# A change to a kernel

A Trainium2 kernel in raw Bass. Each change is traced through the code before it is run; then its result is given, and at the end why.

## The inputs

From the reference program:

~~~python
D_MODEL = 1024
BATCH = 1
SEQ = 1024
DEPTH = 1
DEC_BATCH = 8
DEC_SEQ = 4
PAST_LEN = 8192
PAGE_SIZE = 128
H_A = 4
HD_A = 128
D_A = H_A * HD_A
CONV_W = 4
GDN_CHUNK = 64
H_B = 4
DH_B = 64
D_B = H_B * DH_B
SGU_CHUNK = 128
H_C = 4
N_C = 64
D_C = H_C * N_C
RANK_W = 64
RANK_A = 64
RANK_G = 128
D_MIX = D_A + D_B + D_C
AB_SPLITS = (D_A, D_A, D_A, D_A, H_A, H_A, D_B, D_B)
C_SPLITS = (D_C, D_C, D_C, RANK_W, RANK_A, RANK_G)
C_OFF = sum(AB_SPLITS)
N_C_IN = sum(C_SPLITS)
N_IN = C_OFF + N_C_IN
N_GROUPS = 4
EXPERTS_PER_GROUP = 4
N_EXPERTS = N_GROUPS * EXPERTS_PER_GROUP
TOP_K_IN_GROUP = 2
D_FF_E = 512
NORM_EPS = 1e-6
LN_EPS = 1e-5
GN_EPS = 64e-5
kernel_name = "hymba_style_gdn_sgu_rwkv7_hmoe_step"
~~~

The reference program's inputs, by name, type and shape:

~~~text
x_prompt: float32 [1, 1024, 1024]
x_sample: float32 [8, 4, 1024]
state_gdn: float32 [1, 8, 4, 128, 128]
state_gdn_conv: float32 [1, 8, 3, 1536]
state_rwkv: float32 [1, 8, 4, 64, 64]
state_rwkv_shift: float32 [1, 8, 1024]
norm_mix: float32 [1, 1024]
norm_ffn: float32 [1, 1024]
norm_final: float32 [1024]
w_in: float32 [1, 1024, 3592]
gdn_conv_w: float32 [1, 4, 1536]
gdn_a_log: float32 [1, 4]
gdn_dt_bias: float32 [1, 4]
gdn_norm_w: float32 [1, 128]
sgu_ln_w: float32 [1, 256]
sgu_ln_b: float32 [1, 256]
sgu_w: float32 [1, 4, 128, 128]
sgu_b: float32 [1, 4, 128]
rwkv_mu: float32 [1, 1024]
rwkv_w0: float32 [1, 256]
rwkv_w_up: float32 [1, 64, 256]
rwkv_a0: float32 [1, 256]
rwkv_a_up: float32 [1, 64, 256]
rwkv_g_up: float32 [1, 128, 256]
rwkv_k_k: float32 [1, 256]
rwkv_k_a: float32 [1, 256]
rwkv_r_k: float32 [1, 4, 64]
rwkv_ln_w: float32 [1, 256]
rwkv_ln_b: float32 [1, 256]
w_out: float32 [1, 1024, 1024]
router_group_w: float32 [1, 1024, 4]
router_group_b: float32 [1, 4]
router_expert_w: float32 [1, 1024, 16]
router_expert_b: float32 [1, 16]
expert_w_gate: float32 [1, 16, 1024, 512]
expert_w_up: float32 [1, 16, 1024, 512]
expert_w_down: float32 [1, 16, 512, 1024]
~~~

## The kernel

This version passes the check below. Parts that the changes do not touch are left out, as marked.

~~~python
from contextlib import ExitStack
import math
import numpy as np
import concourse.bass as bass
from concourse import mybir
ds = bass.ds
F32 = mybir.dt.float32
U32 = mybir.dt.uint32
I32 = mybir.dt.int32
ALU = mybir.AluOpType
ACT = mybir.ActivationFunctionType
AX_X = mybir.AxisListType.X
P = 128
D = 1024
KD = D // P
SEQ = 1024
NT = SEQ // P
NB, TB = 8, 4
NS = NB * TB
NTOK = SEQ + NS
NEXT = NTOK + NB
TILES = NT + 1
CH = 352
H = 4
HA = 128
HC = 64
CW = 4
DA, DB, DC = H * HA, H * HC, H * HC
# ... lines 29 to 36 left out
ROWS = {}
_at = 0
for _n, _r in (("norm_mix", 8), ("norm_ffn", 8), ("gdn_conv_w", 48), ("rwkv_mu", 8), ("rwkv_w0", 2), ("rwkv_a0", 2),
               ("rwkv_k_k", 2), ("rwkv_k_a", 2), ("rwkv_r_k", 2), ("rwkv_ln_w", 2), ("rwkv_ln_b", 2),
               ("gdn_norm_w", 1)):
# ... lines 42 to 48 stand in the diff
FIN_SEMS = "w x0 x1 x2 x3 x4 x5 x6 x7 x8 ones rstd y out".split()
GATE_PE = {"columns": 1, "transposes": 2, "sums": 3, "rows": 4}
GATE_ACT = {"columns": 1, "exps": 2, "decays": 3, "rows": 4}
# ... lines 52 to 57 stand in the diff
ROUND = 1.5 * 2.0 ** 23
NE, NG, EPG, FF = 16, 4, 4, 512
# ... lines 60 to 66 left out
    def sb(self, name, *shape, dt=F32):
        return self.stack.enter_context(self.nc.sbuf_tensor(name, list(shape), dt))
def bc(ap, axis, n):
    u = ap.unsqueeze(axis)
    shape = list(u.shape)
    shape[axis] = n
    return u.to_broadcast(shape)
# ... lines 74 to 86 left out
def make_masks(pool, m, s):
# ... lines 88 to 127 left out
    g.nop().then_inc(s.masks, 1)
def build(nc, A, O, debug=None):
    with ExitStack() as root:
        root.enter_context(nc.allow_non_contiguous_dma(reason="small transposed parameters and state rows"))
        def sems(prefix, names):
            return Names(**{n: root.enter_context(nc.semaphore(prefix + n)) for n in names})
        s = Names(**{n: nc.alloc_semaphore(name="s_" + n) for n in SEMS})
        ps = root.enter_context(nc.psum_tensor("ps", [P, 8, 512], F32))
        C = Ctx(nc, root)
        m = Names()
        m.ident, m.ones, m.causal, m.blk64 = (C.sb(n, P, P) for n in ("ident", "ones", "causal", "blk64"))
# ... lines 139 to 142 left out
        vecs = C.sb("vecs", P, NROWS)
        m.omka = C.sb("one_minus_ka", P, 2)
# ... lines 145 to 152 left out
        Q = Ctx(nc, persist)
# ... lines 154 to 159 left out
        def vec(name, i=0, n=1):
            a = ROWS[name][0] + i
            return vecs[:, a:a + n]
        pre = [Q.sb(f"pre_{u}", P, 3 + SEQ + NB * (3 + TB)) for u in range(2)]
        kk = [pre[c][:, 0:NTOK] for c in range(2)]
        def place(name, off, *shape):
            with ExitStack() as area:
                if off:
                    area.enter_context(nc.sbuf_tensor("below_" + name, [P, off], F32))
                return area.enter_context(nc.sbuf_tensor(name, list(shape), F32))
        LATE = 14592
        vbn = place("vbn", 0, P, 2, NTOK)
        m.sguS = place("sgu_wT_sample", 2112, NS, H, NS)
# ... lines 173 to 176 left out
        hT = place("hT", 4032, P, KD, NEXT)
# ... lines 178 to 199 left out
        near_inv = {x: nc.dram_tensor(f"near_inverse_rows_{x}", [P, 32, 32], F32, kind="Internal").ap() for x in "AC"}
        gc_rows = nc.dram_tensor("log_decay_rows", [NT * H, P], F32, kind="Internal").ap()
        gc_sample = nc.dram_tensor("sample_log_decay_rows", [H, NS], F32, kind="Internal").ap()
        order = ["v0", "v1", "u0", "u1"] + [f"q{j}" for j in range(12)] + ["c2", "c3", "tails", "c6", "c7", "c0"] \
# ... lines 204 to 206 left out
        at = {b: n for n, b in enumerate(order)}
        weighted = [b for b in order if b[0] in "vuqcz"]
        base = {"v": COL_U + DB, "u": COL_U, "q": 0, "c": COL_C, "z": 3 * DA}
        rows = lambda i: P if i < NT else NS
# ... lines 211 to 213 left out
        rowtab = stage[0:NROWS, 0:P]
        cs_in = stage[0:NB * 3, 640:640 + 3 * DA]
        hp_in = stage[0:NB, 2176:2176 + D]
        x = [stage[:, 3200 + i * D:3200 + (i + 1) * D] for i in range(NT)] + [zg[:, 1, 0:D]]
        junk = zg[:, 0, 0:D]
        dg = [bb[:, 0, u * P:u * P + P] for u in range(2)]
        sguw = lw[:, 0, 0:H * P].rearrange("p (h n) -> p h n", h=H)
        last_rows = lw[0:1 + NB, 1, 0:D]
# ... lines 222 to 232 left out
        tails_rows = vbf[0:3 + NB * 3, 0:3 * DA]
# ... lines 234 to 240 stand in the diff
            u = at[b] % 2
# ... lines 242 to 250 stand in the diff
                def load_x(i):
                    src = A["x_prompt"][0, i * P:i * P + P, :] if i < NT else A["x_sample"].rearrange("b t d -> (b t) d")
                    sp.dma_start(x[i][0:rows(i), :], src).then_inc(x_in[i], 16)
# ... lines 254 to 259 left out
                load_w(0)
# ... lines 261 to 267 stand in the diff
                        (sgb[0:64, :, :], A["sgu_b"][0].rearrange("(c x) t -> x c t", x=2)[0].partition_broadcast(64)),
# ... lines 269 to 272 left out
                    sp.dma_start(dst, src).then_inc(s.small, 16)
                sp.wait_ge(s.wgz, 1)
                sp.dma_start(wg[:, :, 0:2 * H], A["w_in"][0, :, COL_GATE:COL_U].rearrange("(k p) c -> p k c", p=P)).then_inc(s.small, 16)
                def decays_in():
                    sp.wait_ge(s.gate_act, GATE_ACT["rows"])
                    sp.dma_start(gc_rows, gcr[:]).then_inc(s.gco, 16)
                    sp.dma_start(gc_sample, gcs[:]).then_inc(s.gco, 16)
                    sp.wait_ge(s.gco, 32)
                    for r in BLOCKS:
                        sp.dma_start(decA[r], gc_rows[:, r].partition_broadcast(32)).then_inc(s.decay_in, 16)
                def to_instances(x, n, rows, inv):
                    sp.wait_ge(s.near_rows, n)
                    sp.dma_start(near[x], rows[:]).then_inc(s.near_out, 16)
# ... lines 286 to 288 left out
                def norms_by_head(n):
                    sp.wait_ge(s.rs, n + 1)
                    sp.dma_start(norm_rows[n], acc[n][0:P:32, :]).then_inc(s.rs_out, 16)
                    sp.wait_ge(s.rs_out, 16 * (n + 1))
                    sp.wait_ge(s.rs_in, 16 * H * n)
                    for i in range(H):
                        sp.dma_start(spread[n][i], norm_rows[n, i].partition_broadcast(P)).then_inc(s.rs_in, 16)
                for j in range(2, len(weighted)):
                    b = weighted[j]
                    sp.wait_ge(s.pj, at[weighted[j - 2]] + 1)
# ... lines 299 to 307 left out
                    if b == "z0":
                        sp.wait_ge(s.invA, 1)
                        sp.dma_start(near_inv["A"], invA[:]).then_inc(s.near_out, 16)
# ... lines 311 to 313 left out
                    if b == "z2":
                        sp.wait_ge(s.invC, 1)
                        sp.dma_start(near_inv["C"], invC[:]).then_inc(s.near_out, 16)
# ... lines 317 to 319 left out
            def _(pool):
                make_ident(pool, m, s)
                pool.memset(wg[:], 0.0).then_inc(s.wgz, 1)
                make_masks(pool, m, s)
                for b in range(NB):
                    for h in range(H):
                        pool.dma_start(m.sguS[TB * b:TB * b + TB, h, TB * b:TB * b + TB],
                                       A["sgu_w"][0, h, 0:TB, 0:TB].rearrange("t s -> s t")).then_inc(s.samp_w, 16)
                pool.wait_ge(s.samp_w, 16 * NB * H)
                pool.tensor_tensor(m.sguS[:], m.sguS[:], bc(m.causal4[:], 1, H), ALU.mult).then_inc(s.sguS, 1)
                pool.wait_ge(s.shc, 2)
                pool.dma_start(O["shift_prompt"].rearrange("o b d -> (o b) d"), last_rows[0:1, :]).then_inc(s.shift_out, 16)
                pool.dma_start(O["shift_sample"].rearrange("o b d -> (o b) d"), last_rows[1:1 + NB, :]).then_inc(s.shift_out, 16)
# ... lines 333 to 345 left out
                pool.wait_ge(s.ev, at["tails"] + 1)
                pool.dma_start(O["gdn_conv_prompt"][0, 0], tails_rows[0:3, :]).then_inc(s.out_c, 16)
                pool.dma_start(O["gdn_conv_sample"].rearrange("o b j c -> (o b j) c"), tails_rows[3:27, :]).then_inc(s.out_c, 16)
                pool.wait_ge(s.shift_out, 32)
# ... lines 350 to 357 left out
            def _(pe):
                def scaled_tile(i):
                    n, b = rows(i), 4 + 2 * (i % 2)
                    pe.wait_ge(s.dg, i + 1)
                    if i >= 2:
                        pe.wait_ge(s.hT, i - 1)
                    for k in range(KD):
                        last = pe.matmul(ps[:, b + k // 4, (k % 4) * P:(k % 4) * P + n], x[i][0:n, k * P:k * P + P], dg[i % 2][0:n, 0:n],
                                         start=True, stop=True)
                    last.then_inc(s.xT, 1)
                def begin(b):
                    j = weighted.index(b)
                    pe.wait_ge(w_in[j % 2], 16 * (j // 2 + 1))
                    if at[b] >= 2:
                        pe.wait_ge(s.ev, at[b] - 1)
# ... lines 373 to 396 left out
                def last_tokens(half):
                    for k in range(4):
                        last = pe.transpose(ps[0:1 + NB, 7, k * P:k * P + P], hT[:, 4 * half + k, SEQ - 1:NTOK:TB], m.ident[:])
                    last.then_inc(s.shT, 1)
# ... lines 401 to 407 left out
                def mix(i):
                    t0, k, n = batches[i]
                    pe.wait_ge(s.vn, i + 1)
                    if i == 2:
                        pe.wait_ge(s.sguS, 1)
                    if i >= 1:
                        pe.wait_ge(s.vout, i)
                    w = sguT if n == P else m.sguS
                    for j in range(k):
                        for h in range(H):
                            last = pe.matmul(ps[64 * (h % 2):64 * (h % 2) + 64, 6 + j // 2, (j % 2) * 256 + (h // 2) * P:(j % 2) * 256 + (h // 2) * P + n],
# ... lines 419 to 427 stand in the diff
                chunk("v0", 0)
                for i in range(4, 7):
                    scaled_tile(i)
                pe.wait_ge(s.hT, 6)
                chunk("v0", 1)
# ... lines 433 to 439 stand in the diff
                    last = pe.transpose(ps[:, 3, 288 + NB * k:288 + NB * k + NB], hp_in[:, k * P:k * P + P], m.ident[0:NB, 0:NB])
                last.then_inc(s.setupT, 1)
                pe.wait_ge(s.hT, TILES)
# ... lines 443 to 449 stand in the diff
                last_tokens(0)
                columns("u0")
                pe.wait_ge(s.sgTd, 1)
                pe.wait_ge(s.shc, 1)
                pe.wait_ge(s.ev, at["v1"] + 1)
# ... lines 455 to 460 left out
                values(2)
# ... lines 462 to 468 stand in the diff
                            pe.matmul(ps[NS * c:NS * c + NS, 6, 0:256], wg[:, k, :], hT[:, k, 256 * c:256 * c + 256], start=(k == 0), stop=(k == KD - 1))
                    for k in range(KD):
                        last = pe.matmul(ps[0:NS, 6, 256:256 + NS], wg[:, k, :], hT[:, k, SEQ:NTOK], start=(k == 0), stop=(k == KD - 1))
# ... lines 472 to 488 left out
                for j in range(1, 12):
                    columns(f"q{j}", lambda c: log_decay_sums() if (j, c) == (10, 0) else log_decay_rows() if (j, c) == (11, 0) else None)
                    if j == 3:
                        pe.wait_ge(s.vc, 3)
                        pe.wait_ge(s.shc, 2)
# ... lines 494 to 504 left out
                def part(n, *cs):
                    def parts():
                        if n == 0 and cs[0] == 0:
                            pe.wait_ge(s.gate_act, GATE_ACT["rows"])
# ... lines 509 to 541 left out
                pe.wait_ge(s.ev, at["tails"] - 1)
# ... lines 543 to 550 left out
                for j, (wt, lo, hi, blk, c0) in enumerate((
                        (lora, 0, 64, 6, 0), (lora, 0, 64, 6, 1), (lora, 64, 128, 6, 0), (lora, 64, 128, 6, 1),
                        (gup, 0, 128, 7, 0), (gup, 0, 128, 7, 1))):
                    pe.wait_ge(s.ev, at[f"l{j}"] - 1)
# ... lines 555 to 561 left out
                def columns_z3(c):
                    if c == 0:
                        begin("z3")
                        pe.wait_ge(s.ev, at["z2"] + 1)
                    if c == 2:
                        pe.wait_ge(s.zte, 1)
                    for k in range(KD):
                        last = pe.matmul(ps[:, (4, 5, 4)[c], 0:CH], wbuf[weighted.index("z3") % 2][:, k, :], hT[:, k, c * CH:c * CH + CH],
                                         start=(k == 0), stop=(k == KD - 1))
                    last.then_inc(s.zt, 1)
# ... lines 572 to 588 stand in the diff
                    act.wait_ge(x_in[i], 16)
                    act.activation(junk[0:n, :], x[i][0:n, :], ACT.Square, accum_out=ssq[0:n, i, 0:1])
                    act.drain()
                    act.activation(ssq[0:n, i, 1:2], ssq[0:n, i, 0:1], ACT.Ln, scale=1.0 / D, bias=NORM_EPS)
                    act.drain()
                    act.activation(ssq[0:n, i, 0:1], ssq[0:n, i, 1:2], ACT.Exp, scale=-0.5).then_inc(s.rstd, 1)
                def out(b, dst, f, bias=0.0):
                    act.wait_ge(s.pj, at[b] + 1)
                    act.activation(dst.rearrange("p (a n) -> p a n", n=CH), pbank(b)[:, :, 0:CH], f, bias=bias).then_inc(s.ev, 1)
                def out_conv(j):
                    b, u = f"q{j}", j % 2
                    act.wait_ge(s.pj, at[b] + 1)
                    if j == 0:
                        act.wait_ge(s.vec, 1)
                    if j >= 2:
                        act.wait_ge(s.conv, j - 1)
                    act.activation(pre[u][:, 3:3 + 2 * CH].rearrange("p (a n) -> p a n", n=CH), pbank(b)[:, 0:2, 0:CH], ACT.Copy)
# ... lines 606 to 609 left out
                def out_shift(j):
                    b, n = f"c{j}", shift_order.index(j)
                    buf, bufS = shift[n % 2], shiftS[n % 2][:]
                    act.wait_ge(s.pj, at[b] + 1)
# ... lines 614 to 620 left out
                def squares(n):
                    act.wait_ge(s.shift_out, 32)
# ... lines 623 to 627 left out
                def square(c):
                    act.wait_ge(s.kr, c + 1)
                    act.wait_ge(s.rs_out, 32)
# ... lines 631 to 655 left out
                for j in range(12):
# ... lines 657 to 684 left out
                    if j == 10:
                        act.wait_ge(s.gate_pe, GATE_PE["rows"])
# ... lines 687 to 700 left out
                act.wait_ge(s.pj, at["tails"] + 1)
# ... lines 702 to 718 left out
                act.wait_ge(s.pj, at["l5"] + 1)
# ... lines 720 to 733 left out
                prompt.act_first(act)
# ... lines 735 to 740 left out
                prompt.act_tiles(act, out_z3)
                prompt.act_last(act)
            @block.vector
            def _(dve):
                for u in range(2):
                    dve.memset(pre[u][:, 0:3], 0.0)
# ... lines 747 to 756 stand in the diff
                    if i >= 2:
                        dve.wait_ge(s.xT, i - 1)
                    dve.tensor_scalar(dg[i % 2][0:n, 0:n], m.ident[0:n, 0:n], ssq[0:n, i, 0:1], None, ALU.mult).then_inc(s.dg, 1)
                def channels(i):
                    n, b = rows(i), 4 + 2 * (i % 2)
                    dve.wait_ge(s.xT, i + 1)
                    dve.tensor_tensor(hT[:, :, tokens(i):tokens(i) + n], ps[:, b:b + 2, :].rearrange("p a (k n) -> p (a k) n", n=P)[:, :, 0:n],
# ... lines 764 to 769 stand in the diff
                    channels(i)
# ... lines 771 to 776 stand in the diff
                dve.wait_ge(s.sgT, 1)
                dve.tensor_tensor(sguT[:], ps[:, 6, :].rearrange("p (h t) -> p h t", h=H), bc(m.causal[:], 1, H), ALU.mult).then_inc(s.sgTd, 1)
                def last_tokens(half):
                    dve.wait_ge(s.shT, half + 1)
                    dve.tensor_copy(last_rows[:, half * 512:half * 512 + 512], ps[0:1 + NB, 7, :]).then_inc(s.shc, 1)
# ... lines 782 to 787 left out
                def centre(i):
                    t0, k, n = batches[i]
                    src = ps[0:n, 6:8, :].rearrange("p a (h d) -> p (a h) d", d=HC)[:, 0:k * H, :]
# ... lines 791 to 796 left out
                    dve.tensor_tensor(c3, src, bc(mu, 2, HC), ALU.subtract).then_inc(s.vc, 1)
# ... lines 798 to 811 left out
                def gate(i):
# ... lines 813 to 815 left out
                    for c in range(2):
                        o = tmp.rearrange("p t h d -> p (t h d)")[:, c * 512:c * 512 + k * n]
                        src = ps[:, 6:8, :].rearrange("p a (j c n) -> p (a j) c n", j=2, c=2)[:, 0:k, c, 0:n]
# ... lines 819 to 827 left out
                def conv(j):
                    u = j % 2
                    dve.wait_ge(s.ev, at[f"q{j}"] + 1)
# ... lines 831 to 846 left out
                def shifted(j):
                    buf, bufS = shift[shift_order.index(j) % 2], shiftS[shift_order.index(j) % 2][:]
                    dve.wait_ge(s.ev, at[f"c{j}"] + 1)
# ... lines 850 to 916 left out
                def early_decays(e):
# ... lines 918 to 920 left out
                    if e == 2:
                        dve.wait_ge(s.pj, at["tails"] + 1)
# ... lines 923 to 942 left out
                conv(0)
# ... lines 944 to 950 stand in the diff
                scale(2)
# ... lines 952 to 979 left out
                dve.wait_ge(s.ev, at["l3"] + 1)
                for c in range(2):
                    dve.scalar_tensor_tensor(kc_part, bb[:, c, :], vec("rwkv_k_a", c), cb[:, 2 + c, :], ALU.mult, ALU.mult)
                    dve.drain()
                    dve.scalar_tensor_tensor(cb[:, 2 + c, :], cb[:, 2 + c, :], m.omka[:, c:c + 1], kc_part, ALU.mult, ALU.add).then_inc(s.kc, 1)
# ... lines 985 to 1011 left out
                dve.wait_ge(s.pj, at["l5"] + 1)
# ... lines 1013 to 1015 left out
                prompt.dve_first(dve)
                prompt.dve_tiles(dve)
# ... lines 1018 to 1024 stand in the diff
                      weight=F.sb("slot_weights", P, TABLE), first=F.sb("first_slot", P, NE + 4 + RING, dt=U32))
# ... lines 1026 to 1039 stand in the diff
        return place("p_" + name, at_end[0] - (math.prod(shape[1:]) + 7 & ~7), *shape)
    MR, LB = sb("MR", P, H, 2, P), sb("LB", P, H, P)
# ... lines 1042 to 1061 left out
    gq, at, KR = [gq0, gq1], [at0, at1], [KR0, KR1]
# ... lines 1063 to 1075 left out
    def pool_tiles(pool):
# ... lines 1077 to 1084 left out
        def keys(e):
            pool.wait_ge(s.e123, e + 1)
            if e == 0:
                pool.wait_ge(pr.bk, 1)
# ... lines 1089 to 1107 left out
        pool.wait_ge(pr.near_out, NEAR_OUT["inverse_A"])
        decays(0)
        pool.wait_ge(pr.mixd, 8)
# ... lines 1111 to 1113 left out
        pool.wait_ge(pr.pj, z3 - 1)
# ... lines 1115 to 1143 left out
                pool.tensor_tensor(rk[:], rk[:], bc(g.vec("rwkv_r_k", 0, 2), 2, P), ALU.mult).then_inc(s.bon, 1)
# ... lines 1145 to 1497 left out
    def dve_tiles(dve):
# ... lines 1499 to 1512 left out
        for t in range(-1, NT):
# ... lines 1514 to 1558 left out
            def gated():
                dve.wait_ge(s.sqo, now)
                dve.scalar_tensor_tensor(g.zg[:, :, cols(t)], bank(6), g.vec("gdn_norm_w"), g.zg[:, :, cols(t)], ALU.mult, ALU.mult).then_inc(s.og, 1)
# ... lines 1562 to 1604 left out
    def decay_rows(sp, e):
        sp.dma_start(gq[e % 2][:], gc_rows[e * H:e * H + H, :].partition_broadcast(P)).then_inc((s.gq0, s.gq1)[e % 2], 16)
    def sp_first(sp):
        sp.wait_ge(pr.near_gram, 1 + NT)
        decay_rows(sp, 0)
    def sp_tiles(sp):
        for e in range(NT):
            if e == 0:
                sp.wait_ge(s.nz, 1)
                sp.wait_ge(pr.near_out, NEAR_OUT["inverse_A"])
                sp.wait_ge(pr.near_out, NEAR_OUT["inverse_C"])
# ... lines 1616 to 1618 left out
            for x in "AC":
                for b, r in enumerate(BLOCKS):
                    sp.dma_start(TTs[x][e % 2][r, b % 2], near_inv[x][32 * b + 4 * e:32 * b + 4 * e + 4].rearrange("h c i -> c h i")).then_inc(
                        (s.near0, s.near1)[e % 2], 16)
            if e == 1:
                sp.wait_ge(pr.zt, 3)
# ... lines 1625 to 1628 left out
        S_in, z_in, _ = sample_views(g)
        sp.wait_ge(s.trv, NT)
# ... lines 1631 to 1636 stand in the diff
            for q in range(2):
                sp.dma_start(z_in[r, q, :, h // 2, r], A["state_rwkv"][0, 4 * q:4 * q + 4, h].rearrange("b v k -> v b k")).then_inc(early.z, 16)
        for h in range(H):
            sp.dma_start(S_in[h], A["state_gdn"][0, :, h].rearrange("b k v -> k b v")).then_inc(early.s, 16)
    def act_last(act):
        act.wait_ge(s.Sup, NT)
        act.dma_start(O["gdn_prompt"][0, 0].rearrange("h k v -> k h v"), S[:]).then_inc(early.final, 16)
        act.wait_ge(s.fin, 1)
        for x in range(2):
            r = slice(64 * x, 64 * x + 64)
            act.dma_start(O["rwkv_prompt"][0, 0].rearrange("(c x) v k -> x v c k", x=2)[x], Zp[r, :, r]).then_inc(early.final, 16)
    return Names(pool_tiles=pool_tiles, pe_tiles=pe_tiles, act_first=act_first, act_tiles=act_tiles, act_last=act_last, dve_first=dve_first,
                 dve_tiles=dve_tiles, sp_first=sp_first, sp_tiles=sp_tiles)
TAIL_SEMS = """zeros xo i4 gql mk mkc zt zc scan aex e123 krb krk eg kqd dtp dexp gA gAd kdc gC gCd tokc tt1 fl t1 yl ym wl tt2 X xq Xc xc vn pp vnew pc
o y on ysc yn oT bon yT sout tokm vm sc dS Sup dz zadd zdec zo zof st_out w x0 x1 wr wrn out x2 h2 h2p hT hTd h2o0 h2o1 lp lpc lg lgd rs chosen tot rank
exd ex row rw slot id table once""".split()
def sample_views(g):
    S = [g.qkv[:, 8 + h, 0:SEQ].rearrange("p (b v) -> p b v", b=NB) for h in range(H)]
    zin = g.lw[:, :, 0:SEQ].rearrange("p q (b c k) -> p q b c k", b=4, c=2)
    Z = g.cb[:, 4:6, 0:SEQ].rearrange("p q (b c k) -> p q b c k", b=4, c=2)
    return S, zin, Z
def mixed_rows(g):
    return [g.zg[:, k, :] for k in range(4)] + [g.ub[:, k, :] for k in range(2)] + [g.cb[:, 6 + k, :] for k in range(2)]
# ... lines 1660 to 1666 stand in the diff
    tokm = g.bb[:, 1, 0:SEQ].rearrange("p (x b v) -> p x b v", x=2, b=NB)
    h2T = [g.kk[u][:, 0:D].rearrange("p (k n) -> p k n", k=KD) for u in range(2)]
    h2 = [g.cb[:, u, 0:D] for u in range(2)]
    mix = mixed_rows(g)
    sm = slice(SEQ, NTOK)
    order = list(range(NT - 1)) + [NT, NT - 1]
    rows = lambda i: P if order[i] < NT else NS
    where = lambda i: sm if order[i] == NT else slice(order[i] * P, order[i] * P + P)
    LAST = TILES - 1
# ... lines 1676 to 1683 stand in the diff
        gmx, den = (T.sb(k, P, TILES) for k in ("r_gmax", "r_den"))
        top = T.sb("r_top_logits", P, 2, TILES)
        better = T.sb("r_better", P, TILES * (1 + NG), EPG)
        place = T.sb("r_place", P, 2, TILES, NG + NE)
        before_t = T.sb("r_chosen_before", P, TILES - 1, NE)
        valid = route.valid
# ... lines 1690 to 1698 left out
        quad, back = T.sb("column_group", P, 1), T.sb("rows_behind", P, 1)
        fours = T.sb("r_fours", P, 1)
# ... lines 1701 to 1707 stand in the diff
        l4 = T.sb("lev1_by_head", NS, H, NS)
        mk = T.sb("s_masks", P, 171)
# ... lines 1710 to 1713 left out
        gch, eg, egn = (wide(a).rearrange("p (h n) -> p h n", h=H) for a in range(5, 8))
        tok = g.cb[:, 2, 0:192].rearrange("p (x k) -> p x k", x=3)
# ... lines 1716 to 1722 stand in the diff
        el = T.sb("s_chunk_decay", P, 2, NB)
# ... lines 1724 to 1726 left out
        r = [slice(64 * (h % 2), 64 * (h % 2) + 64) for h in range(H)]
# ... lines 1728 to 1734 stand in the diff
        parts = ((0, NT - 1), (NT - 1, TILES))
        counts, totals, table, table4 = ps[:, 6, 0:TILES * NE], ps[:, 3, 0:NE], ps[:, 4, 0:TABLE], ps[:, 5, 0:TABLE]
        table_w = ps[:, 7, 128:128 + TABLE]
        once = place[0:2 * ROWS_SLOT].rearrange("p c t n -> p (c t n)")[:, 0:TABLE]
        i4 = route.i4
        by_group = lambda a: a.rearrange("p h n -> p (h n)")
        with nc.Block() as block:
            @block.sync
            def _(sp):
# ... lines 1744 to 1757 stand in the diff
                    sp.dma_start(sum_rows[where(i), :], x_tile(i)).then_inc(s.xo, 16)
                for i in range(6):
                    out_rows(i)
                    if i == 0:
# ... lines 1762 to 1768 stand in the diff
                out_rows(6)
                out_rows(7)
                sp.wait_ge(s.zof, 1)
                for h in range(H):
                    for a in range(2):
                        sp.dma_start(O["rwkv_sample"][0, 4 * a:4 * a + 4, h].rearrange("b v k -> v b k"), zin[r[h], a, :, h // 2, r[h]]).then_inc(s.st_out, 16)
# ... lines 1775 to 1777 left out
                load_gate_up(sp, A, wgu[0], 0, moe_sems.g0)
                sp.wait_ge(s.st_out, 16 * 3 * H)
                load_down(sp, A, wd[0], 0, moe_sems.d0)
                sp.wait_ge(s.h2o0, 16 * ((TILES + 1) // 2))
                sp.wait_ge(s.h2o1, 16 * (TILES // 2))
                sp.wait_ge(s.xo, 16 * (TILES + 2))
            @block.gpsimd
            def _(pool):
# ... lines 1786 to 1807 left out
                pool.tensor_tensor(windows(qbm[:]), by_seq(g.qkv[:, 0:4, sm]), by_seq(eg), ALU.mult).then_inc(s.kqd, 1)
# ... lines 1809 to 1819 left out
                for h in range(H):
                    zz = Z[r[h], :, :, h // 2, r[h]]
# ... lines 1822 to 1824 left out
                for c in range(2):
                    of_c = slice(c * TILES, c * TILES + TILES)
                    pool.tensor_tensor(Aid[:, of_c, 0:ROWS_SLOT], Arow[:, of_c], behind[:], ALU.mult).then_inc(s.id, 1)
            @block.tensor
            def _(pe):
                def project(i, half, ks=range(KD)):
                    n = rows(i)
                    if i >= 1 and ks[0] == 0:
                        pe.wait_ge(s.x2, 2 * (i - 1) + half + 1)
# ... lines 1834 to 1837 left out
                def transposes(i, halves=(0, 1)):
# ... lines 1839 to 1841 left out
                    elif i >= 1:
                        pe.wait_ge(s.hT, i)
                        pe.wait_ge(s.lgd, i)
                    for a in halves:
                        pe.wait_ge(s.x2, 2 * i + a + 1)
# ... lines 1847 to 1918 left out
                def grams_c():
# ... lines 1920 to 1924 left out
                    for y in range(3):
                        for h in range(H):
                            src = KB[r[h], h // 2, y, :] if y < 2 else g.cb[r[h], 4 + h // 2, sm]
# ... lines 1928 to 2087 left out
            def _(act):
# ... lines 2089 to 2188 left out
                for a, (t0, t1) in enumerate(parts):
                    act.wait_ge(s.exd, a + 1)
                    act.activation(route.exps[:, t0:t1], route.exps[:, t0:t1], ACT.Exp).then_inc(s.ex, 1)
            @block.vector
            def _(dve):
                def residual(i, half):
                    n = rows(i)
                    if i:
                        dve.wait_ge(s.out, 2 * i + half - 1)
                    else:
                        dve.wait_ge(pre.out, half + 1)
                    x = x_tile(i)[:, half * 512:half * 512 + 512]
                    dve.tensor_tensor(x, x, ps[0:n, half, :], ALU.add).then_inc(s.x2, 1)
                def logits(i):
                    n, t = rows(i), order[i]
# ... lines 2204 to 2207 left out
                    last = dve.tensor_tensor_scan(ac[:, j, :], m.reset4[:], g.lw[:, j, sm], 0.0, ALU.mult, ALU.add)
                last.then_inc(s.scan, 1)
# ... lines 2210 to 2216 stand in the diff
                    dve.memset(ring_at[:, a:a + 1], (RING + 1.0) / 2 - 1 - a)
                for c in range(4):
# ... lines 2219 to 2222 left out
                dve.memset(wr[:, :, W:32], 0.0)
# ... lines 2224 to 2232 left out
                dve.tensor_scalar(spare[:], iota[:, 0:ROWS_SLOT], 4.0, 4.0 * NTOK, ALU.mult, ALU.add)
                dve.tensor_scalar(quad[:], quad[:], 1.0 - 4.0 * ROWS_SLOT, 4.0 * (NTOK + P - 1), ALU.mult, ALU.add)
# ... lines 2235 to 2237 left out
                dve.drain()
# ... lines 2239 to 2245 stand in the diff
                dve.drain()
                dve.wait_ge(s.gql, 16 * (H + 1))
                dve.tensor_scalar(at, gct, GC, 0.0, ALU.subtract, ALU.min).then_inc(s.dtp, 1)
                dve.wait_ge(s.dexp, 1)
                dve.tensor_tensor(at, at, RW[:, NS:2 * NS], ALU.mult)
                dve.drain()
                dve.wait_ge(s.gA, 1)
                dve.scalar_tensor_tensor(LT[:, 0, :], ps[:, 5, 32:64], BETA, at, ALU.mult, ALU.mult)
                dve.tensor_tensor(atq, ps[:, 5, 0:32], at, ALU.mult).then_inc(s.gAd, 1)
                residual(0, 1)
# ... lines 2256 to 2258 left out
                dve.tensor_tensor(LB, ps[:, 6, 96:128], RW[:, NS:2 * NS], ALU.mult).then_inc(s.gCd, 1)
                dve.drain()
# ... lines 2261 to 2266 stand in the diff
                residual(1, 1)
# ... lines 2268 to 2273 stand in the diff
                dve.tensor_tensor(TT2, TT1, ps[:, 4, 128:192].rearrange("p (x n) -> p x n", x=2), ALU.subtract).then_inc(s.tt2, 1)
                residual(2, 1)
                residual(3, 0)
# ... lines 2277 to 2279 left out
                residual(3, 1)
# ... lines 2281 to 2286 left out
                residual(4, 0)
                logits(2)
                residual(4, 1)
# ... lines 2290 to 2313 left out
                for h in range(H):
                    zz = Z[r[h], :, :, h // 2, r[h]]
# ... lines 2316 to 2442 left out
def experts(nc, A, O, s, f, ps, m, g, route, h2_rows, sum_rows):
    with ExitStack() as st:
        T = Ctx(nc, st)
# ... lines 2446 to 2450 left out
        xr, xT = (T.sb(n, P, KD, ROWS_SLOT) for n in ("slot_raw_T", "slot_T"))
# ... lines 2452 to 2706 left out
~~~

## The check

Each version is built for the chip and then run in the instruction-level simulator with its race detector on. The run must end, and the outputs must be finite and agree with the reference within bounds. A version can fail by a data race, a semaphore race, a deadlock, NaN or inf, wrong values, a read of memory that it has not written, or a refusal by the build. The simulator fills memory that was never written with NaN and refuses most reads of bytes that still belong to an earlier tile. The race detector takes semaphore waits and drains, with what follows from them, as order. Queue order serves between TensorE's matmuls and transposes, except in the row-tile case below; on another engine it does not order a compute instruction's write after an earlier compute instruction's read, whatever the distance. It also counts as data races, when nothing orders them, two engines on one PSUM bank and 32-partition quadrant, reads included; two matmuls from different row tiles of one tiling mode into one bank and quadrant; and two Pool instructions in which different Q7 cores both read or both write the same 16 partitions, the cores being counted from each operand's start partition. A wait on an engine's compute instruction covers its earlier compute instructions. Most reads of SBUF or PSUM bytes last written under another tensor's name are refused, padding included.

## Change 1, to the kernel above

~~~diff
--- before.py
+++ after.py
@@ -42,7 +42,7 @@
     ROWS[_n] = (_at, _r)
     _at += _r
 NROWS = _at
-SEMS = """ident masks wgz sguS rows cs sw small samp_w x0 x1 x2 x3 x4 x5 x6 x7 x8 rstd dg xT hT vec setupT sgT sgTd shT shc shift_out rs_out rs_in
+SEMS = """ident masks wgz sguS rows cs small samp_w x0 x1 x2 x3 x4 x5 x6 x7 x8 rstd dg xT hT vec setupT sgT sgTd shT shc shift_out rs_out rs_in
 w0 w1 pj ev vT vc var vr vn mix vout rows_out conv silu tails out_c sq nrm nrm_ln rs nrm_done mixd drv kr kc gate_pe gate_act gate_dve gco bk zt zte
 decay_in decay near_exp near_gram near_read near_rows near_out near_in invA invC esc ekr""".split()
 MOE_SEMS = "g0 g1 g2 d0 d1 d2 r0 r1 r2 r3 st ix xg xTp xT gu silu he hT down acc y0 y1 y2 y3".split()
@@ -52,6 +52,7 @@
 GATE_DVE = {"inputs": 1, "ready": 2, "sums": 3, "decays": 4}
 NEAR_OUT = {"rows_A": 16, "inverse_A": 32, "rows_C": 48, "inverse_C": 64}
 ROWS_SLOT, SLOTS, RING = 32, 96, 4
+RESIDUAL_AT, ROUTE_SIZE = 2496, 448
 SPARE = ROWS_SLOT * RING
 ROUNDS = (SLOTS + 1) // RING + 1
 TABLE = ROUNDS * RING + RING
@@ -234,7 +235,6 @@
         gt = vbf[:, 3 * DA:3 * DA + 256 + NS]
         by_bank = lambda a: a.rearrange("p (e x) n -> p x e n", x=2)
         batches = [(0, 4, P), (4, 4, P), (NT, 1, NS)]
-        nrow_dmas = len(ROWS)
         def smp(buf, off, w, lo, hi):
             return buf[:, off:off + NB * w].rearrange("p (b t) -> p b t", t=w)[:, :, lo:hi]
         def pbank(b):
@@ -242,9 +242,10 @@
             return ps[:, 3 * u:3 * u + 3, :]
         g = Names(qkv=qkv, zg=zg, ub=ub, cb=cb, lw=lw, bb=bb, kk=kk, vec=vec, g_all=g_all, beta_all=beta_all,
                             gcum=gcum, kdf=kdf, gl_all=gl_all, glS=glS)
-        early = sems("pre_", "zz z s w out final".split())
+        x_first = place("residual_first", RESIDUAL_AT + NT * D, P, D)
+        early = sems("pre_", "zz z s w x0 out final".split())
         prompt_sems = Names(**{n: nc.alloc_semaphore(name="tp_" + n) for n in PROMPT_SEMS})
-        prompt = prompt_stage(place, LATE, nc, A, O, prompt_sems, s, at["z3"] + 1, early, ps, m, g, gc_rows, near_inv)
+        prompt = prompt_stage(place, LATE, x_first, nc, A, O, prompt_sems, s, at["z3"] + 1, early, ps, m, g, gc_rows, near_inv)
         with nc.Block() as block:
             @block.sync
             def _(sp):
@@ -261,7 +262,19 @@
                 for i in range(4, TILES):
                     load_x(i)
                 load_w(1)
-                sp.dma_start(sguw, A["sgu_w"][0].rearrange("h t s -> t h s")).then_inc(s.sw, 16)
+                for n, (r0, r) in ROWS.items():
+                    src = A[n]
+                    if n == "gdn_conv_w":
+                        src = src.rearrange("o j (b p) -> (o j b) p", p=P)
+                    elif n == "rwkv_r_k":
+                        src = src.rearrange("o (r a) n -> (o r) (a n)", a=2)
+                    else:
+                        src = src.rearrange("o (r p) -> (o r) p", p=P)
+                    if n != "norm_mix":
+                        sp.dma_start(rowtab[r0:r0 + r, :], src).then_inc(s.cs, 16)
+                sp.dma_start(cs_in, A["state_gdn_conv"].rearrange("o b j c -> (o b j) c")).then_inc(s.cs, 16)
+                sp.dma_start(hp_in, A["state_rwkv_shift"][0]).then_inc(s.cs, 16)
+                sp.dma_start(sguw, A["sgu_w"][0].rearrange("h t s -> t h s")).then_inc(s.small, 16)
                 for dst, src in (
                         (lnwb[:, 0, :], A["sgu_ln_w"][0].partition_broadcast(P)),
                         (lnwb[:, 1, :], A["sgu_ln_b"][0].partition_broadcast(P)),
@@ -419,9 +432,10 @@
                                              vc[0:n, t0 + j, h, :], w[0:n, h, :], start=True, stop=True)
                     last.then_inc(s.mix, 1)
                 pe.wait_ge(s.ident, 1)
-                pe.wait_ge(s.rows, 16 * nrow_dmas)
-                pe.transpose(ps[:, 3, 0:NROWS], rowtab, m.ident[0:NROWS, 0:NROWS]).then_inc(s.setupT, 1)
-                for i in range(4):
+                scaled_tile(0)
+                pe.wait_ge(s.rows, 16)
+                pe.transpose(ps[:, 3, 0:KD], rowtab[0:KD], m.ident[0:KD, 0:KD]).then_inc(s.setupT, 1)
+                for i in range(1, 4):
                     scaled_tile(i)
                 begin("v0")
                 pe.wait_ge(s.hT, 3)
@@ -433,7 +447,8 @@
                 for i in range(7, TILES):
                     scaled_tile(i)
                 pe.wait_ge(s.vec, 2)
-                pe.wait_ge(s.cs, 32)
+                pe.wait_ge(s.cs, 16 * (len(ROWS) + 1))
+                pe.transpose(ps[:, 3, 352:352 + NROWS], rowtab, m.ident[0:NROWS, 0:NROWS])
                 for b in range(12):
                     pe.transpose(ps[:, 3, 24 * b:24 * b + 24], cs_in[:, b * P:b * P + P], m.ident[0:24, 0:24])
                 for k in range(KD):
@@ -443,7 +458,7 @@
                 pe.wait_ge(s.hT, TILES + 1)
                 chunk("v0", 2).then_inc(s.pj, 1)
                 columns("v1")
-                pe.wait_ge(s.sw, 16)
+                pe.wait_ge(s.small, 16 * 11)
                 for h in range(H):
                     last = pe.transpose(ps[:, 6, h * P:h * P + P], sguw[:, h, :], m.ident[:])
                 last.then_inc(s.sgT, 1)
@@ -462,7 +477,7 @@
                 last_tokens(1)
                 g_p = g_all[:, 0:NT, :].rearrange("p t h -> p (t h)")
                 def gate_columns():
-                    pe.wait_ge(s.small, 16 * 10)
+                    pe.wait_ge(s.small, 16 * 11)
                     pe.wait_ge(s.vout, 3)
                     for k in range(KD):
                         for c in range(4):
@@ -572,17 +587,7 @@
                 prompt.pe_tiles(pe, columns_z3)
             @block.scalar
             def _(act):
-                for n, (r0, r) in ROWS.items():
-                    src = A[n]
-                    if n == "gdn_conv_w":
-                        src = src.rearrange("o j (b p) -> (o j b) p", p=P)
-                    elif n == "rwkv_r_k":
-                        src = src.rearrange("o (r a) n -> (o r) (a n)", a=2)
-                    else:
-                        src = src.rearrange("o (r p) -> (o r) p", p=P)
-                    act.dma_start(rowtab[r0:r0 + r, :], src).then_inc(s.rows, 16)
-                act.dma_start(cs_in, A["state_gdn_conv"].rearrange("o b j c -> (o b j) c")).then_inc(s.cs, 16)
-                act.dma_start(hp_in, A["state_rwkv_shift"][0]).then_inc(s.cs, 16)
+                act.dma_start(rowtab[0:KD, :], A["norm_mix"].rearrange("o (r p) -> (o r) p", p=P)).then_inc(s.rows, 16)
                 act.preload_act_table_set(LNEXP)
                 def stats(i):
                     n = rows(i)
@@ -747,10 +752,6 @@
                 dve.memset(st4[:], 1.0)
                 dve.drain()
                 dve.sem_inc(s.vec, 1)
-                dve.wait_ge(s.setupT, 1)
-                dve.tensor_copy(vecs[:], ps[:, 3, 0:NROWS]).then_inc(s.vec, 1)
-                dve.drain()
-                dve.tensor_scalar(m.omka[:], vec("rwkv_k_a", 0, 2), -1.0, 1.0, ALU.mult, ALU.add)
                 def diagonal(i):
                     n = rows(i)
                     dve.wait_ge(s.rstd, i + 1)
@@ -764,6 +765,9 @@
                                       bc(vec("norm_mix", 0, KD), 2, n), ALU.mult).then_inc(s.hT, 1)
                 dve.wait_ge(s.ident, 1)
                 diagonal(0)
+                dve.wait_ge(s.setupT, 1)
+                dve.tensor_copy(vecs[:, 0:KD], ps[:, 3, 0:KD]).then_inc(s.vec, 1)
+                dve.drain()
                 for i in range(TILES):
                     if i + 1 < TILES:
                         diagonal(i + 1)
@@ -771,6 +775,9 @@
                 for u in range(2):
                     dve.memset(shift[u][:, 0:1], 0.0)
                 dve.wait_ge(s.setupT, 2)
+                dve.tensor_copy(vecs[:, KD:NROWS], ps[:, 3, 352 + KD:352 + NROWS])
+                dve.drain()
+                dve.tensor_scalar(m.omka[:], vec("rwkv_k_a", 0, 2), -1.0, 1.0, ALU.mult, ALU.add)
                 dve.tensor_copy(hT[:, :, NTOK:NEXT], ps[:, 3, 288:288 + KD * NB].rearrange("p (k b) -> p k b", b=NB))
                 dve.tensor_copy(cst[:].rearrange("p a b -> p (a b)"), ps[:, 3, 0:12 * 24]).then_inc(s.hT, 1)
                 dve.wait_ge(s.masks, 1)
@@ -944,7 +951,7 @@
                 centre(2)
                 last_tokens(1)
                 conv(1)
-                dve.wait_ge(s.small, 16 * 10)
+                dve.wait_ge(s.small, 16 * 11)
                 scale(0)
                 conv(2)
                 scale(1)
@@ -1018,7 +1025,6 @@
         nc.clear_and_free_semaphores(list(prompt_sems.values()) + list(s.values()))
         nc.all_engine_barrier()
         F = Ctx(nc, root)
-        xy = F.sb("residual", P, TILES, D)
         route = Names(w=F.sb("choice_weights", P, 2, TILES), token=F.sb("slot_rows", P, TABLE, dt=U32),
                       idx=F.sb("gather_rows", P, RING, dt=U32), exps=F.sb("choice_exps", P, TILES, NG + 1), valid=F.sb("valid_sample_row", P, 1),
                       i4=F.sb("ident_by_head", 2 * NS, H, NS),
@@ -1026,14 +1032,14 @@
         h2_rows = nc.dram_tensor("h2_rows", [NTOK + SPARE, D], F32, kind="Internal").ap()
         sum_rows = nc.dram_tensor("sum_rows", [NTOK + SPARE, D], F32, kind="Internal").ap()
         moe_sems = sems("e_", MOE_SEMS)
-        output_stage(nc, A, O, sems("o_", TAIL_SEMS), early, moe_sems, ps, m, g, xy, route, h2_rows, sum_rows, gc_sample)
+        output_stage(nc, A, O, sems("o_", TAIL_SEMS), early, moe_sems, ps, m, g, x_first, route, h2_rows, sum_rows, gc_sample)
         experts(nc, A, O, moe_sems, sems("f_", FIN_SEMS), ps, m, g, route, h2_rows, sum_rows)
         if debug:
             debug(nc, locals())
 PROMPT_SEMS = """init gq0 gq1 scan aex e123 el rkb krk dtp dexp kqd gram lta0 ltA atT tokT tokc gramK evK gramB lb0 lb1 near0 near1 nz nT
 YA YC mA mC UA UC uA uC tfA tfC trv vtok trk kdec ks X xq xc pp pc vn vnew dz y1 yc z zp dS o sqo og Sup osum rs ymu yd sqy yvar yrs bon xb bv odA odC
 stT fin""".split()
-def prompt_stage(place, late, nc, A, O, s, pr, z3, early, ps, m, g, gc_rows, near_inv):
+def prompt_stage(place, late, x_first, nc, A, O, s, pr, z3, early, ps, m, g, gc_rows, near_inv):
     at_end = [0]
     def sb(name, *shape):
         at_end[0] += math.prod(shape[1:]) + 7 & ~7
@@ -1631,6 +1637,7 @@
         sp.wait_ge(s.trk, NT)
         sp.wait_ge(s.kqd, NT)
         sp.dma_start(g.qkv[:, 0:KD, 0:D], A["w_out"][0].rearrange("(k p) d -> p k d", p=P)).then_inc(early.w, 16)
+        sp.dma_start(x_first[:], A["x_prompt"][0, 0:P]).then_inc(early.x0, 16)
         sp.wait_ge(early.zz, 1)
         for h in range(H):
             r = slice(64 * (h % 2), 64 * (h % 2) + 64)
@@ -1660,7 +1667,7 @@
 def row_choice_views(g):
     n, ub, bb = 2 * TILES, *(b[:].rearrange("p a n -> p (a n)") for b in (g.ub, g.bb))
     return ub[:, 0:n * ROWS_SLOT].rearrange("p (a n) -> p a n", n=ROWS_SLOT), bb[:, 0:n * TABLE].rearrange("p (a n) -> p a n", n=TABLE)
-def output_stage(nc, A, O, s, pre, moe_sems, ps, m, g, xy, route, h2_rows, sum_rows, gc_sample):
+def output_stage(nc, A, O, s, pre, moe_sems, ps, m, g, x_first, route, h2_rows, sum_rows, gc_sample):
     wo = g.qkv[:, 0:KD, 0:D]
     S, zin, Z = sample_views(g)
     vm = g.bb[:, 0, 0:SEQ].rearrange("p (b v) -> p b v", b=NB)
@@ -1676,8 +1683,12 @@
     W = NG + NE
     with ExitStack() as st:
         T = Ctx(nc, st)
+        kbm, pairs_of = T.sb("s_k_windows", P, H, 36 * NB), T.sb("pairs_of_choices", P, 2 * TILES, ROWS_SLOT)
+        wr = T.sb("w_router", P, KD, 32)
+        T.sb("up_to_residual", P, RESIDUAL_AT - ROUTE_SIZE - H * 36 * NB - 2 * TILES * ROWS_SLOT - KD * 32)
+        xy = T.sb("residual", P, NT, D)
+        T.sb("under_residual_first", P, D)
         ssq = T.sb("ffn_ssq", P, TILES, 2)
-        wr = T.sb("w_router", P, KD, 32)
         part = T.sb("logit_parts", P, P)
         rb = T.sb("router_bias", P, NG + NE)
         L = T.sb("logits", P, TILES, NG + NE)
@@ -1701,7 +1712,6 @@
         by_ring, ring_at = T.sb("r_slots_by_ring", P, RING), T.sb("r_ring_offsets", P, RING)
         behind = T.sb("rows_from_spare", P, TILES, ROWS_SLOT)
         spare = T.sb("spare_rows", P, ROWS_SLOT)
-        pairs_of = T.sb("pairs_of_choices", P, 2 * TILES, ROWS_SLOT)
         Aid = g.ub[:].rearrange("p a n -> p (a n)")[:, 2 * TILES * ROWS_SLOT:6 * TILES * ROWS_SLOT].rearrange("p (a n) -> p a n", n=2 * ROWS_SLOT)
         den = T.sb("r_choice_den", P, TILES)
         Arow, Bcol = row_choice_views(g)
@@ -1716,7 +1726,7 @@
         XC, PC, yc, yn = (g.cb[:, 2, 192 + a * HC:256 + a * HC] for a in range(4))
         LT, tl, TT1, T1, Ym, TT2, MR = (g.cb[:, 2, 448 + a * 64:512 + a * 64].rearrange("p (x n) -> p x n", x=2) for a in range(7))
         LB, at, atq, gct = (g.cb[:, 2, 896 + a * NS:928 + a * NS] for a in range(4))
-        kbm, qbm = T.sb("s_k_windows", P, H, 36 * NB), T.sb("s_q_windows", P, H, 36 * NB)
+        qbm = T.sb("s_q_windows", P, H, 36 * NB)
         krm = T.sb("s_kr_windows", P, 2, 2, 36 * NB)
         KR, KB = T.sb("s_KR", P, 2, 2, NS), T.sb("s_KB", P, 2, 2, NS)
         ac, ax, e2 = (T.sb("s_" + k, P, 2, NS) for k in ("acum", "aexc", "e_minus"))
@@ -1728,7 +1738,7 @@
         by_seq = lambda a: a.rearrange("p x (b t) -> p x b t", t=TB)
         windows = lambda a: a.rearrange("p x (b w) -> p x b w", w=36)[:, :, :, 0:TB]
         def x_tile(i):
-            return xy[0:NS, NT, :] if order[i] == NT else xy[:, order[i], :]
+            return xy[0:NS, 0, :] if order[i] == NT else xy[:, order[i], :] if order[i] else x_first[:]
         def xT_of(i, a):
             return ps[:, (4 if i == LAST else 2) + a, :].rearrange("p (k n) -> p k n", n=P)
         logit_bank = lambda i: 7 if i == LAST else 2
@@ -1744,14 +1754,14 @@
                 sp.dma_start(gch, gc_sample.partition_broadcast(P)).then_inc(s.gql, 16)
                 for h in range(H):
                     sp.dma_start(gct[q[h], :], gc_sample[h, :].partition_broadcast(NS)).then_inc(s.gql, 16)
-                sp.dma_start(xy[:, 0:2, :], A["x_prompt"][0, 0:2 * P].rearrange("(t p) d -> p t d", p=P)).then_inc(s.x0, 16)
+                sp.dma_start(xy[:, 1, :], A["x_prompt"][0, P:2 * P]).then_inc(s.x0, 16)
                 sp.dma_start(wr[:, :, 0:NG], A["router_group_w"][0].rearrange("(k p) c -> p k c", p=P)).then_inc(s.wr, 16)
                 sp.dma_start(wr[:, :, NG:NG + NE], A["router_expert_w"][0].rearrange("(k p) c -> p k c", p=P)).then_inc(s.wr, 16)
                 sp.dma_start(rb[:, 0:NG], A["router_group_b"][0].partition_broadcast(P)).then_inc(s.wr, 16)
                 sp.dma_start(rb[:, NG:NG + NE], A["router_expert_b"][0].partition_broadcast(P)).then_inc(s.wr, 16)
                 sp.wait_ge(pre.final, 16 * 3)
                 sp.dma_start(xy[:, 2:NT, :], A["x_prompt"][0, 2 * P:SEQ].rearrange("(t p) d -> p t d", p=P)).then_inc(s.x1, 16)
-                sp.dma_start(xy[0:NS, NT, :], A["x_sample"].rearrange("b t d -> (b t) d")).then_inc(s.x1, 16)
+                sp.dma_start(xy[0:NS, 0, :], A["x_sample"].rearrange("b t d -> (b t) d")).then_inc(s.x1, 16)
                 def out_rows(i):
                     sp.wait_ge(s.h2, i + 1)
                     sp.dma_start(h2_rows[where(i), :], h2[i % 2][0:rows(i), :]).then_inc((s.h2o0, s.h2o1)[i % 2], 16)
@@ -1762,7 +1772,7 @@
                         sp.wait_ge(s.zeros, 1)
                         for spare_of in (h2_rows, sum_rows):
                             sp.dma_start(spare_of[NTOK:NTOK + SPARE, :].rearrange("(r p) d -> p r d", p=ROWS_SLOT),
-                                         bc(xy[NS:2 * NS, NT, :], 1, RING)).then_inc(s.xo, 16)
+                                         bc(xy[NS:2 * NS, 0, :], 1, RING)).then_inc(s.xo, 16)
                 sp.wait_ge(s.Sup, 2)
                 for h in range(H):
                     sp.dma_start(O["gdn_sample"][0, :, h].rearrange("b k v -> k b v"), S[h]).then_inc(s.st_out, 16)
@@ -2210,7 +2220,6 @@
                 for j in range(2):
                     last = dve.scalar_tensor_tensor(srk[:, j, :], g.cb[:, j, sm], g.vec("rwkv_r_k", j), g.cb[:, 2 + j, sm], ALU.mult, ALU.mult)
                 last.then_inc(s.bon, 1)
-                dve.memset(xy[NS:2 * NS, NT, :], 0.0).then_inc(s.zeros, 1)
                 dve.memset(pairs_of[:], 0.0)
                 dve.memset(before_t[:, 0], 0.0)
                 for a in range(RING):
@@ -2239,7 +2248,7 @@
                 dve.tensor_tensor(behind[:], bc(ids[:], 2, ROWS_SLOT), bc(spare[:], 1, TILES), ALU.subtract)
                 dve.drain()
                 dve.tensor_scalar(behind[:, NT, :], behind[:, NT, :], valid[:], None, ALU.mult)
-                dve.wait_ge(s.x0, 16)
+                dve.wait_ge(pre.x0, 16)
                 residual(0, 0)
                 dve.wait_ge(s.mk, 1)
                 dve.tensor_copy(mk[:], ps[:, 4, 0:171]).then_inc(s.mkc, 1)
@@ -2261,6 +2270,7 @@
                 dve.tensor_tensor(tl, LT, bc(LEV0, 1, 2), ALU.mult)
                 dve.drain()
                 dve.tensor_tensor(TT1, bc(EYE, 1, 2), tl, ALU.subtract).then_inc(s.tt1, 1)
+                dve.wait_ge(s.x0, 16)
                 residual(1, 0)
                 dve.wait_ge(s.wr, 16 * 4)
                 dve.tensor_tensor(wr[:], wr[:], bc(g.vec("norm_ffn", 0, KD), 2, 32), ALU.mult).then_inc(s.wrn, 1)
@@ -2268,6 +2278,7 @@
                 dve.wait_ge(s.yl, 1)
                 dve.tensor_tensor(Ym, ps[:, 4, 64:128].rearrange("p (x n) -> p x n", x=2), bc(FM, 1, 2), ALU.mult).then_inc(s.ym, 1)
                 dve.wait_ge(s.x1, 32)
+                dve.memset(xy[NS:2 * NS, 0, :], 0.0).then_inc(s.zeros, 1)
                 residual(2, 0)
                 logits(0)
                 dve.wait_ge(s.wl, 1)
~~~

### Trace

1. Hunks, in order.
   - SEMS drops `sw`.
   - New constants `RESIDUAL_AT, ROUTE_SIZE = 2496, 448`; `nrow_dmas` goes.
   - `x_first` is placed at `RESIDUAL_AT + NT * D`; `early` gains `x0`; `prompt_stage` takes `x_first`.
   - SP now loads 11 parameter groups, `cs_in` and `hp_in` on `s.cs`, and `sguw` on `s.small`.
   - PE does `scaled_tile(0)`, then an 8-row transpose; the full `rowtab` transpose comes later, to bank 3 columns 352 on.
   - Waits become `cs` 16*13 and `small` 16*11 (PE twice, DVE once).
   - ACT keeps only the `norm_mix` load.
   - DVE copies `vecs` in two parts, and `omka` moves.
   - `xy` leaves F and enters T with `kbm`, `pairs_of`, `wr` and a filler before it.
   - `sp_tiles` loads `x_first`.
   - `x_tile`, the loads, the zero rows and the `x0` waits are remapped.

2. `s.cs`. The ROWS entries number 12, and `if n != "norm_mix"` leaves 11. With `cs_in` and `hp_in` there are 13 DMAs, 208. The wait is `16 * (len(ROWS) + 1)` = 208, the full sum, so no partial completion can meet it. `s.rows` gets one DMA, 16, and the wait is 16. Both counts agree.

3. `s.small`. The old total was 10 including `wg`; `sguw` makes 11, 176. Can PE's earlier wait before the `sguw` transposes hang? The only printed SP wait before the last of these is `sp.wait_ge(s.wgz, 1)`, met by Pool's early memset, which depends on nothing from PE. No cycle. The full 176 proves that all 11 landed. The DVE wait before `scale(0)` was raised too.

4. Start-up cycle between PE, DVE and ACT. PE's `scaled_tile(0)` needs `dg` 1. DVE does `diagonal(0)` after `rstd` 1, and only then waits `setupT` 1. PE then needs `rows` 16 and increments `setupT`. DVE copies columns 0:8, increments `vec` to 2, drains, and enters the loop: `diagonal(1)` needs `rstd` 2, and `channels(0)` needs `xT` 1, already given. For i=2, `dg[0]` is rewritten after `xT` 1. At i=8, `scaled_tile(8)` waits `hT` 7, given by `channels(6)`. All can advance, and the drain makes `vecs` visible to the first `channels`.

5. Bank 3. NROWS = 8+8+48+8+2*7+1 = 87. The `cst` transposes take 0:288, the shift ones 288:352, and the rows 352:439, within 512. PE writes the bank again only after `vec` 2, so DVE's first read is over. The scaled tiles use banks 4 to 7 and `v0` banks 0 to 2. `setupT` 2 sits on the last transpose, so DVE's second copy sees all of them. Then `v1` uses banks 3 to 5, after `hT` TILES+1, which is attached to the last of DVE's bank 3 reads. No conflict.

6. Late `vecs` columns. Who could read them before they are written? The copy precedes the `cst` copy that increments `hT` to 10. PE reaches `pj` for `v0` only after `hT` 10, and ACT's evacuations wait on `pj`. A wait on the `cst` copy covers the earlier copy on DVE. `omka` reads `vecs` after a drain. `rowtab` rows 0:8 come from ACT's DMA, covered for PE by `rows`; the others by `cs`. This closes.

7. Address of `x_first`. Its offset is 2496+8192 = 10688 to 11712 words. Route tensors, padded to 8 words: 18→24, 104, 4→8, 45→48, 1→8, 128, 104, 24. The sum is 448, equal to ROUTE_SIZE. Then `kbm` 4*288 = 1152, `pairs_of` 18*32 = 576, `wr` 256, filler 2496-448-1984 = 64. So `xy` starts at 2496 and ends at 10688, and `under_residual_first` covers exactly `x_first`. Nothing printed writes under that filler name, so the bytes remain last written as `residual_first`. The common base of `place` and F rests on allocations left out. Net growth is 64 words.

8. The early load of `x_first`. `hT` spans 4032 to 12544 and overlaps it. Its last matmuls are those of `z3`, and SP passes `sp.wait_ge(pr.zt, 3)` at e=1 before the tail loads, so `hT` is dead. Are prompt buffers there still in use at `trk`/`kqd` NT? Their placement is left out; printed lines show no overlap. The destination is SBUF, dtype F32, issued from SP, and legal.

9. Writes over storage still read by `early.final` DMAs of `S` and `Zp`. The loads of `xy[:, 2:NT]` and of the sample into `xy[0:NS, 0, :]` follow `pre.final` 48. Tile 1 at 3520 to 4544, and `kbm`, `pairs_of`, `wr` at 448 to 2432, have no such wait. Formerly the unguarded low span was tiles 0 and 1, 0 to 2048. Where `S` and `Zp` lie is in omitted lines, so this stays an open risk and not a finding.

10. Output order. `order` = 0..6, 8, 7. `x_tile(0)` has `order[0]` = 0 and gives `x_first[:]`; `x_tile(7)` gives `xy[0:NS, 0, :]`; `x_tile(8)` gives `xy[:, 7, :]`, inside NT=8. Tile 0 is read after `pre.x0` 16, one DMA. Tile 1 is read after `s.x0` 16, placed before `residual(1, 0)`. Tiles 2 on follow `x1` 32, two DMAs. Each load has its own wait.

11. Zero rows. The memset covers partitions 32 to 63 of `xy` tile 0, the sample partitions 0 to 31: disjoint. It follows `x1`, hence `pre.final`. SP's spare-row DMAs wait `zeros` 1 after `out_rows(0)`. DVE reaches the memset before `logits(0)`, and its `x1` wait needs only SP loads issued before `out_rows`, so no cycle arises. The source is written under `residual` and read under it.

12. Experts now allocate from 448 up, over `kbm` and `xy`. SP ends the output block with `h2o0`, `h2o1` and `xo` waits (`TILES + 2` = 9 rows writes + 2 spare ones), so reads of `xy` and `x_first` are complete before reuse.

13. Weighing: every printed count, order and address agrees. The riskiest new access is the early DMA into `residual_first`; `pr.zt` 3 closes it against `hT`, while the exact 448-word sum closes its address. The remaining doubt is overlap with omitted prompt buffers, which would appear as a data race. The forecast is a pass.

Verdict before the run: it passes the check (chance of passing: 73 in 100).

### Result

The version passed the check. It also gave the right result on a Trainium2 chip.

## Why change 1 passed

A near version read memory that it had not written, or went out of bounds:

~~~text
RuntimeError: Attempt to read data for sbuf tensor residual (id: 212) accessed memory that's potentially conflicting with
  - residual_first (line 170, 
~~~

From that version to this one:

~~~diff
--- before.py
+++ after.py
@@ -1033,5 +1033,5 @@
         sum_rows = nc.dram_tensor("sum_rows", [NTOK + SPARE, D], F32, kind="Internal").ap()
         moe_sems = sems("e_", MOE_SEMS)
-        output_stage(nc, A, O, sems("o_", TAIL_SEMS), early, moe_sems, ps, m, g, route, h2_rows, sum_rows, gc_sample)
+        output_stage(nc, A, O, sems("o_", TAIL_SEMS), early, moe_sems, ps, m, g, x_first, route, h2_rows, sum_rows, gc_sample)
         experts(nc, A, O, moe_sems, sems("f_", FIN_SEMS), ps, m, g, route, h2_rows, sum_rows)
         if debug:
@@ -1668,5 +1668,5 @@
     n, ub, bb = 2 * TILES, *(b[:].rearrange("p a n -> p (a n)") for b in (g.ub, g.bb))
     return ub[:, 0:n * ROWS_SLOT].rearrange("p (a n) -> p a n", n=ROWS_SLOT), bb[:, 0:n * TABLE].rearrange("p (a n) -> p a n", n=TABLE)
-def output_stage(nc, A, O, s, pre, moe_sems, ps, m, g, route, h2_rows, sum_rows, gc_sample):
+def output_stage(nc, A, O, s, pre, moe_sems, ps, m, g, x_first, route, h2_rows, sum_rows, gc_sample):
     wo = g.qkv[:, 0:KD, 0:D]
     S, zin, Z = sample_views(g)
@@ -1687,5 +1687,6 @@
         wr = T.sb("w_router", P, KD, 32)
         T.sb("up_to_residual", P, RESIDUAL_AT - ROUTE_SIZE - H * 36 * NB - 2 * TILES * ROWS_SLOT - KD * 32)
-        xy = T.sb("residual", P, TILES, D)
+        xy = T.sb("residual", P, NT, D)
+        T.sb("under_residual_first", P, D)
         ssq = T.sb("ffn_ssq", P, TILES, 2)
         part = T.sb("logit_parts", P, P)
@@ -1738,5 +1739,5 @@
         windows = lambda a: a.rearrange("p x (b w) -> p x b w", w=36)[:, :, :, 0:TB]
         def x_tile(i):
-            return xy[0:NS, 0, :] if order[i] == NT else xy[:, order[i] or NT, :]
+            return xy[0:NS, 0, :] if order[i] == NT else xy[:, order[i], :] if order[i] else x_first[:]
         def xT_of(i, a):
             return ps[:, (4 if i == LAST else 2) + a, :].rearrange("p (k n) -> p k n", n=P)
~~~

`x_first` is placed at offset `RESIDUAL_AT + NT * D` = 2496 + 8192 = 10688, and `sp.dma_start(x_first[:], A["x_prompt"][0, 0:P])` fills it under the name `residual_first`, before the output stage's tensors exist. The code could most easily have broken where that stage reads tile 0. `x_tile` returns `x_first[:]` when `order[i]` is 0, so the bytes are read under the name that wrote them. `xy` ends at `NT` tiles, and `under_residual_first` reserves the next 1024 words without any printed access through it. `dve.wait_ge(pre.x0, 16)` orders the load before `residual(0, 0)`.

In the near version `xy` had `TILES` tiles and tile 0 was read as `xy[:, order[i] or NT, :]`, that is `xy[:, 8, :]`. The message says that a read of `residual` met bytes conflicting with `residual_first`. It does not name the instruction; likely it is the first `residual(0, 0)`. The lines that differ change only the name and extent through which tile 0 is reached. The deciding rule comes from the check: most reads of bytes last written under another tensor's name are refused. It is a rule of bookkeeping, and the near version's behaviour on a chip is not run.

The trace in hindsight. The forecast was right. Steps 7 and 10 together decide it: the bytes "remain last written as `residual_first`", and `order[0]` = 0 gives `x_first[:]`.

Step 13 claims more than was shown in "the exact 448-word sum closes its address". The sum 24+104+8+48+8+128+104+24 = 448 and the filler of 64 words are right, but they fix only the offset from F's base, which step 7 itself leaves to omitted lines. Step 13 also does not name the read under the right name as the main risk.

Steps 7, 8 and 9 rested on left-out lines. The pass settles, for the simulator's checks, the doubts about the prompt buffers and about where `S` and `Zp` lie. Step 12 leaves aside `load_gate_up` into `wgu[0]`, whose place is not printed.

To carry over. When a buffer is loaded early under one tensor's name and a later stage's allocation covers the same bytes, check that every read of them uses the writing name and is ordered after that load; matching addresses alone do not satisfy this checker.
